# Layer-norm transposes of the convolution branch rebuilt around strided block transposes and GpSimd DMAs, plus an ordering constraint on the start of the forgetting-attention task

A Trainium2 kernel in Tile, reviewed for correctness before it was run.

## The reference

~~~python
import math
import jax, jax.numpy as jnp
from jax import lax
import numpy as np
D_MODEL = 1024
BATCH = 1
SEQ = 512
DEPTH = 1
CHUNK = 64
Q_BLOCK = 128
MEM_LEN = 256
HEAD_DIM = 64
BR_W = 512
N_BRANCH = 4
A_HEADS = BR_W // (2 * HEAD_DIM)
F_HEADS = BR_W // HEAD_DIM
CONV_W = BR_W
CONV_K = 31
SC_W = BR_W
SC_K = 3
IN_COLS = 3 * BR_W + (3 * BR_W + F_HEADS) + 2 * CONV_W + 3 * SC_W
X_HEADS = 4
X_HEAD_DIM = 128
X_W = X_HEADS * X_HEAD_DIM
D_FF = 2816
FFN_K = 3
EPS = 1e-6
kernel_name = "hybrid_parallel_gated_streaming_encoder"
def _rms_norm(x, g):
    xf = x.astype(jnp.float32)
    y = xf * lax.rsqrt(jnp.mean(xf * xf, axis=-1, keepdims=True) + EPS)
    return (y * g.astype(jnp.float32)).astype(x.dtype)
def _layer_norm(x, g, b):
    xf = x.astype(jnp.float32)
    mu = jnp.mean(xf, axis=-1, keepdims=True)
    var = jnp.mean(jnp.square(xf - mu), axis=-1, keepdims=True)
    y = (xf - mu) * lax.rsqrt(var + EPS)
    return (y * g.astype(jnp.float32) + b.astype(jnp.float32)).astype(x.dtype)
def _dwconv_causal(x, w):
    K, C = w.shape
    return lax.conv_general_dilated(x, w[:, None, :].astype(x.dtype), window_strides=(1,),
                                    padding=[(K - 1, 0)], dimension_numbers=('NWC', 'WIO', 'NWC'),
                                    feature_group_count=C)
def _diff_attention(q, k, v, lam, t_pos):
    B, S, H = q.shape[:3]
    nb = S // Q_BLOCK
    scale = HEAD_DIM ** -0.5
    qb = q.reshape(B, nb, Q_BLOCK, H, 2, HEAD_DIM).transpose(1, 0, 2, 3, 4, 5)
    tq = t_pos.reshape(nb, Q_BLOCK)
    k_chunk = t_pos // CHUNK
    def one(args):
        q_blk, tq_blk = args
        s = jnp.einsum('bqhcd,bkhcd->bhcqk', q_blk, k, preferred_element_type=jnp.float32) * scale
        mask = k_chunk[None, :] <= (tq_blk // CHUNK)[:, None]
        p = jax.nn.softmax(jnp.where(mask, s, -jnp.inf), axis=-1)
        a = p[:, :, 0] - lam * p[:, :, 1]
        return jnp.einsum('bhqk,bkhe->bqhe', a.astype(v.dtype), v)
    o = lax.map(one, (qb, tq))
    return o.transpose(1, 0, 2, 3, 4).reshape(B, S, H, 2 * HEAD_DIM)
def _forgetting_attention(q, k, v, log_f, t_pos):
    B, S, H = q.shape[:3]
    nb = S // Q_BLOCK
    scale = HEAD_DIM ** -0.5
    c = jnp.cumsum(log_f.astype(jnp.float32), axis=1)
    c_k = c.transpose(0, 2, 1)
    qb = q.reshape(B, nb, Q_BLOCK, H, HEAD_DIM).transpose(1, 0, 2, 3, 4)
    cb = c.reshape(B, nb, Q_BLOCK, H).transpose(1, 0, 3, 2)
    tq = t_pos.reshape(nb, Q_BLOCK)
    def one(args):
        q_blk, c_blk, tq_blk = args
        s = jnp.einsum('bqhd,bkhd->bhqk', q_blk, k, preferred_element_type=jnp.float32) * scale
        s = s + c_blk[..., None] - c_k[:, :, None, :]
        mask = t_pos[None, :] <= tq_blk[:, None]
        p = jax.nn.softmax(jnp.where(mask, s, -jnp.inf), axis=-1)
        return jnp.einsum('bhqk,bkhd->bqhd', p.astype(v.dtype), v)
    o = lax.map(one, (qb, cb, tq))
    return o.transpose(1, 0, 2, 3, 4).reshape(B, S, H * HEAD_DIM)
def setup_inputs(seed: int = 0) -> dict:
    key = jax.random.key(seed)
    ks = iter(jax.random.split(key, 48))
    L, D = DEPTH, D_MODEL
    def nrm(shape, scale):
        return jax.random.normal(next(ks), shape, jnp.float32) * scale
    def gain(shape):
        return 1.0 + nrm(shape, 0.05)
    return {
        "x": nrm((BATCH, SEQ, D), 1.0),
        "mem": nrm((BATCH, MEM_LEN, D), 1.0),
        "norm_mix_pre": gain((L, D)),
        "norm_mix_post": gain((L, D)),
        "w_in": nrm((L, D, IN_COLS), D ** -0.5),
        "b_fgt": 2.0 + nrm((L, F_HEADS), 0.1),
        "lam_q1": nrm((L, HEAD_DIM), 0.1),
        "lam_k1": nrm((L, HEAD_DIM), 0.1),
        "lam_q2": nrm((L, HEAD_DIM), 0.1),
        "lam_k2": nrm((L, HEAD_DIM), 0.1),
        "diff_norm": gain((L, 2 * HEAD_DIM)),
        "b_glu": nrm((L, 2 * CONV_W), 0.02),
        "conv_dw": nrm((L, CONV_K, CONV_W), CONV_K ** -0.5),
        "conv_dw_b": nrm((L, CONV_W), 0.02),
        "conv_ln_g": gain((L, CONV_W)),
        "conv_ln_b": nrm((L, CONV_W), 0.02),
        "sc_w": nrm((L, SC_K, SC_W), SC_K ** -0.5),
        "w_branch": nrm((L, N_BRANCH, BR_W, D), BR_W ** -0.5),
        "w_gate": nrm((L, D, N_BRANCH * D), D ** -0.5),
        "b_gate": nrm((L, N_BRANCH * D), 0.02),
        "w_out": nrm((L, D, D), D ** -0.5),
        "norm_x_pre": gain((L, D)),
        "norm_x_post": gain((L, D)),
        "norm_mem": gain((L, D)),
        "w_xq": nrm((L, D, X_W), D ** -0.5),
        "w_xkv": nrm((L, D, 2 * X_W), D ** -0.5),
        "w_xo": nrm((L, X_W, D), X_W ** -0.5),
        "norm_ffn_pre": gain((L, D)),
        "norm_ffn_post": gain((L, D)),
        "w_up": nrm((L, D, 2 * D_FF), D ** -0.5),
        "ffn_dw": nrm((L, FFN_K, 2 * D_FF), FFN_K ** -0.5),
        "ffn_dw_b": nrm((L, 2 * D_FF), 0.02),
        "w_down": nrm((L, D_FF, D), D_FF ** -0.5),
    }
def reference(x, mem, norm_mix_pre, norm_mix_post, w_in, b_fgt, lam_q1, lam_k1, lam_q2, lam_k2,
              diff_norm, b_glu, conv_dw, conv_dw_b, conv_ln_g, conv_ln_b, sc_w, w_branch, w_gate,
              b_gate, w_out, norm_x_pre, norm_x_post, norm_mem, w_xq, w_xkv, w_xo, norm_ffn_pre,
              norm_ffn_post, w_up, ffn_dw, ffn_dw_b, w_down):
    B, S, D = x.shape
    t_pos = jnp.arange(S, dtype=jnp.int32)
    sizes = [BR_W, BR_W, BR_W, BR_W, BR_W, BR_W, F_HEADS, 2 * CONV_W, SC_W, SC_W, SC_W]
    cuts = [int(v) for v in np.cumsum(sizes)[:-1]]
    for l in range(DEPTH):
        h = _rms_norm(x, norm_mix_pre[l])
        (a_q, a_k, a_v, f_q, f_k, f_v, f_g, c_u, s_x, s_b, s_c) = jnp.split(h @ w_in[l], cuts, axis=-1)
        lambda_init = 0.8 - 0.6 * math.exp(-0.3 * l)
        lam = (jnp.exp(jnp.sum(lam_q1[l].astype(jnp.float32) * lam_k1[l].astype(jnp.float32)))
               - jnp.exp(jnp.sum(lam_q2[l].astype(jnp.float32) * lam_k2[l].astype(jnp.float32))) + lambda_init)
        ya = _diff_attention(a_q.reshape(B, S, A_HEADS, 2, HEAD_DIM), a_k.reshape(B, S, A_HEADS, 2, HEAD_DIM),
                             a_v.reshape(B, S, A_HEADS, 2 * HEAD_DIM), lam, t_pos)
        ya = (_rms_norm(ya, diff_norm[l]) * (1.0 - lambda_init)).reshape(B, S, BR_W)
        log_f = jax.nn.log_sigmoid(f_g.astype(jnp.float32) + b_fgt[l].astype(jnp.float32))
        yf = _forgetting_attention(f_q.reshape(B, S, F_HEADS, HEAD_DIM), f_k.reshape(B, S, F_HEADS, HEAD_DIM),
                                   f_v.reshape(B, S, F_HEADS, HEAD_DIM), log_f, t_pos)
        c_a, c_g = jnp.split(c_u + b_glu[l], 2, axis=-1)
        yc = _dwconv_causal(c_a * jax.nn.sigmoid(c_g), conv_dw[l]) + conv_dw_b[l]
        yc = jax.nn.silu(_layer_norm(yc, conv_ln_g[l], conv_ln_b[l]))
        ys = s_b * _dwconv_causal(s_c * s_x, sc_w[l])
        br = jnp.stack([ya, yf, yc, ys], axis=2)
        proj = jnp.einsum('bsnc,ncd->bsnd', br, w_branch[l])
        gates = jax.nn.sigmoid(h @ w_gate[l] + b_gate[l]).reshape(B, S, N_BRANCH, D)
        mixed = jnp.sum(gates * proj, axis=2) @ w_out[l]
        x = x + _rms_norm(mixed, norm_mix_post[l])
        hx = _rms_norm(x, norm_x_pre[l])
        m = _rms_norm(mem, norm_mem[l])
        xq = (hx @ w_xq[l]).reshape(B, S, X_HEADS, X_HEAD_DIM)
        xk, xv = jnp.split(m @ w_xkv[l], 2, axis=-1)
        xk = xk.reshape(B, MEM_LEN, X_HEADS, X_HEAD_DIM)
        xv = xv.reshape(B, MEM_LEN, X_HEADS, X_HEAD_DIM)
        sx = jnp.einsum('bqhd,bkhd->bhqk', xq, xk, preferred_element_type=jnp.float32) * (X_HEAD_DIM ** -0.5)
        px = jax.nn.softmax(sx, axis=-1).astype(xv.dtype)
        ox = jnp.einsum('bhqk,bkhd->bqhd', px, xv).reshape(B, S, X_W) @ w_xo[l]
        x = x + _rms_norm(ox, norm_x_post[l])
        hf = _rms_norm(x, norm_ffn_pre[l])
        u = _dwconv_causal(hf @ w_up[l], ffn_dw[l]) + ffn_dw_b[l]
        u_g, u_v = jnp.split(u, 2, axis=-1)
        yff = (jax.nn.silu(u_g) * u_v) @ w_down[l]
        x = x + _rms_norm(yff, norm_ffn_post[l])
    return x
_drawn_inputs = setup_inputs
def setup_inputs(seed=0):
    import zlib
    import numpy as np
    out = dict(_drawn_inputs(seed))
    spreads = {}
    factors = {'b_fgt': 40.664,
     'lam_q1': 200.0,
     'lam_k2': 200.0,
     'b_glu': 7.569,
     'conv_dw_b': 4.499,
     'conv_ln_g': 2.99,
     'conv_ln_b': 8.0,
     'b_gate': 8.0,
     'ffn_dw_b': 4.171,
     'diff_norm': 3.879,
     'lam_k1': 8.0}
    for name, (base, spread) in spreads.items():
        noise = np.random.default_rng([zlib.crc32(name.encode()), seed]).standard_normal(out[name].shape)
        drawn = base * np.exp(spread * noise) if base else spread * noise
        out[name] = __import__('jax').numpy.asarray(drawn.astype(out[name].dtype))
    for name, factor in factors.items():
        out[name] = (out[name] * factor).astype(out[name].dtype)
    return out
~~~

## The kernel before

This version passed the check below.

Parts that the change does not touch are left out, as marked.

~~~python
import math
from collections import deque
from contextlib import ExitStack
from types import SimpleNamespace
import concourse.bass as bass
import concourse.tile as tile
from concourse import mybir
from concourse._compat import with_exitstack
F32 = mybir.dt.float32
F32R = mybir.dt.float32r
AF = mybir.ActivationFunctionType
ALU = mybir.AluOpType
AX = mybir.AxisListType
PSUM = bass.MemoryType.PSUM
DRAM = bass.MemoryType.DRAM
P = 128
S = 512
D = 1024
NT = S // P
NK = D // P
BR = 512
HD = 64
MEM = 256
DFF = 2816
NF = DFF // P
EPS = 1e-6
WB = 2 * 520
LINE = 256
HALF_SHIFT = 16
BIG = -float(2.0 ** 100)
LAMBDA_INIT = 0.8 - 0.6 * math.exp(-0.3 * 0)
O_AQ, O_AK, O_AV, O_FQ, O_FK, O_FV, O_FG = 0, 512, 1024, 1536, 2048, 2560, 3072
O_CA, O_CG, O_SX, O_SB, O_SC = 3080, 3592, 4104, 4616, 5128
class Background:
# ... lines 35 to 37 left out
    def add(self, gen, name):
        self.queue.append([name, gen, 0.0])
    def step(self, task):
        try:
            cost, wait = next(task[1])
# ... lines 43 to 58 left out
def hybrid_layer(ctx: ExitStack, tc: tile.TileContext, a: dict, out: bass.AP):
    nc = tc.nc
    V, A, G, PE, SP = nc.vector, nc.scalar, nc.gpsimd, nc.tensor, nc.sync
    gp = ctx.enter_context(tc.tile_pool(name="g", bufs=1))
    psum = ctx.enter_context(tc.tile_pool(name="ps", bufs=4, space=PSUM))
    dram = ctx.enter_context(tc.tile_pool(name="dr", bufs=1, space=DRAM))
    turn_of = SimpleNamespace(n=0, shared=True)
    def bank(tag=None):
# ... lines 67 to 69 left out
        return psum.tile([P, 512], F32, tag=tag, name=f"ps_{tag}", bufs=2)
# ... lines 71 to 76 left out
    ident = gp.tile([P, P], F32, name="ident")
# ... lines 78 to 80 left out
    nhalf = gp.tile([P, 8], F32, name="nhalf")
# ... lines 82 to 84 left out
    small = {n: gp.tile([P, k], F32, name=n) for n, k in (("lam", 1), ("bfg", 8), ("s_dn", 1))}
    ht_tiles = [gp.tile([P, NK, S], F32R, tag=n, name=n) for n in ("hth", "htl")]
    w_tiles, w_used = {}, {"wh": 0, "wl": 0}
    def space(pool, name, n):
        if n:
            pool.tile([P, n // 4], F32, name=name)
    for i in range(8):
        n = ("wh", "wl")[i % 2]
        w_tiles[n, i // 2] = gp.tile([P, WB], F32R, tag=f"{n}{i // 2}", name=n)
        if i == 0:
            small.update((n, gp.tile([P, k], F32, name=n)) for n, k in (("s_b_gate", 32), ("s_b_glu", 8), ("s_ln_g", 4)))
        elif i < 6:
            n = ("fz_raw", "fz", "fe", "fu", "fd")[i - 1]
            small[n] = gp.tile([P, NT * 8], F32, name=n)
# ... lines 99 to 101 left out
    small.update((n, gp.tile([P, k], F32, name=n)) for n, k in (("cq", NT * 8), ("s_ln_b", 4)))
    space(gp, "gap7", 160)
    def weights_tile(kind):
        i = w_used[kind]
        w_used[kind] += 1
        return w_tiles.pop((kind, i), None) or gp.tile([P, WB], F32R, tag=f"{kind}{i % 4}", name=kind)
    def split(ps, hi, lo, scale=None):
        if scale is None:
            A.copy(hi, ps)
            V.tensor_tensor(lo, ps, hi.bitcast(F32), ALU.subtract)
        else:
            A.activation(hi, ps, AF.Copy if isinstance(scale, float) else AF.Identity, scale=scale)
            V.scalar_tensor_tensor(lo, ps, scale, hi.bitcast(F32), ALU.mult, ALU.subtract)
    def same(ins):
        return ins
    def load_raw(src, shape, order=same, more=False):
# ... lines 118 to 124 left out
        else:
            raw = gp.tile([P, WB], F32, tag="wr", name="wr", bufs=2)
        t = raw[:, :n]
        order(SP.dma_start(t.rearrange("p (k c) -> p k c", k=shape[1]) if len(shape) == 3 else t, src))
        return raw, shape
    def split_weights(raw, shape, low=V, order=same, shift=0):
        n = int(math.prod(shape[1:]))
        hi, lo = weights_tile("wh"), weights_tile("wl")
# ... lines 133 to 139 left out
        return view(hi), view(lo)
    def load_weights(src, shape, low=V, order=same, shift=0, more=False):
        return split_weights(*load_raw(src, shape, more=more), low, order, shift)
    def cols(w, c0, n=P, k0=0, nk=NK):
# ... lines 144 to 192 left out
    def rstd_of(pool, parts, n=1):
        m = pool.tile([P, n], F32, tag="st_m", name="st_m", bufs=4)
        r = pool.tile([P, n], F32, tag="st_r", name="st_r", bufs=4)
# ... lines 196 to 200 left out
    def normed(pool, x_t, gain, y_t, ends=None):
        ms = pool.tile([P, 1], F32, tag="st_s", name="st_s", bufs=4)
# ... lines 203 to 218 left out
    def new_ht():
        if ht_tiles:
            return ht_tiles.pop(0), ht_tiles.pop(0)
        return (gp.tile([P, NK, S], F32R, tag="hth", name="hth"),
                gp.tile([P, NK, S], F32R, tag="htl", name="htl"))
    ht = new_ht()
    tc.swap_default_side()
    m1 = tc.tile_pool(name="m1", bufs=1)
    m1p = m1.__enter__()
    tc.swap_default_side()
    m2 = tc.tile_pool(name="m2", bufs=1)
    m2p = m2.__enter__()
    m2b = tc.tile_pool(name="m2b", bufs=1)
    m2bp = m2b.__enter__()
    def e4(dtype=F32):
        return m1p.tile([P, 2, S], dtype, tag="e", name="e", bufs=3)
# ... lines 235 to 239 left out
    gain_src = m2bp.tile([1, D], F32, tag="y8b", name="gain_src", bufs=2)
    keep(A.dma_start(gain_src, a["norm_mix_pre"]))
    gain_row = m1p.tile([P, D], F32, tag="pth", name="gain_row", bufs=2)
    keep(G.memset(gain_row[:, 512:], 0.0))
    ones = m1p.tile([P, P], F32, tag="fbias", name="ones", bufs=2)
# ... lines 245 to 250 left out
    xs = m1p.tile([P, NT, D], F32, tag="v", name="xs")
# ... lines 252 to 255 left out
    mask_a = gp.tile([P, S], F32, name="mask_a")
# ... lines 257 to 277 left out
    for i, plan in enumerate(plans):
        r_t = m1p.tile([P, P], F32, tag="fbias" if i == 2 else "ck", name=f"rows{i}", bufs=2)
# ... lines 280 to 294 left out
    for t in range(2):
        y_t = m1p.tile([P, D], F32, tag="ptl", name="nt", bufs=2)
        parts = [m1p.tile([P, 1], F32, tag=f"st_s{i}", name=f"st_s{i}", bufs=2) for i in range(2)]
# ... lines 298 to 306 left out
    wa = [m1p.tile([P, 6 * S], F32R, tag="qk", name="wa", bufs=2)[:, HALF_SHIFT:HALF_SHIFT + 4 * S].rearrange(
# ... lines 308 to 315 left out
    def gained(t, half):
        sl = slice(half * 512, half * 512 + 512)
        keep(V.scalar_tensor_tensor(y01[t][:, sl], xs[:, t, sl], r01[t], gain[half], ALU.mult, ALU.mult))
    def turn(t, half):
        ps = turned[t, half] = bank("av" if half else "tr")
        for k in range(4):
# ... lines 322 to 324 left out
    def high(t, half):
        keep(A.copy(place(t, half, 0), turned[t, half].rearrange("p (k c) -> p k c", k=4)))
    def low(t, half):
        keep(V.tensor_tensor(place(t, half, 1), turned[t, half].rearrange("p (k c) -> p k c", k=4),
                             place(t, half, 0).bitcast(F32), ALU.subtract))
# ... lines 330 to 368 left out
    for i in range(2):
        for p in range(3):
            first_half(i, p, w_g[i], glu[2:])
            if p == 2 - 2 * i:
                with tc.issue_after(casts[-1].ins):
                    y_t = normed(m1p, xs[:, 2 + i], gain, m1p.tile([P, D], F32, tag="ptl", name="nt", bufs=2))
                to_channels(y_t, ht, 2 + i)
    def pc(name, j=0, n=1):
        i, base = where[name]
        return par[i][:, base + j:base + j + n]
    def to_columns():
        for i, (r_t, n) in enumerate(rows):
            ps = bank("tr")
            transpose(ps[:, :n], r_t[:n, :], n)
            t = gp.tile([P, P], F32, name=f"par{i}")
# ... lines 384 to 398 left out
    class Sums:
        def __init__(self, w, pairs, tile, queue, name):
            self.w, self.tile, self.queue, self.held = w, tile, queue, {}
            self.pairs, self.dram = pairs, dram.tile([pairs * P, 2 * D], F32, name=name)
        def load(self, q):
            if q < self.pairs:
                self.held[q] = [self.tile() for _ in range(2)]
# ... lines 406 to 421 left out
    def load_parts(raw, parts):
        c = 0
        for x in parts:
            SP.dma_start(raw[:, c:c + x.shape[1]], x)
            c += x.shape[1]
    def activation_sums(x, z, eng):
        eng.tensor_tensor(x[:, 2], x[:, 1], z[:, 1], ALU.add)
        eng.tensor_tensor(x[:, 3], x[:, 0], x[:, 1], ALU.subtract)
        eng.tensor_tensor(x[:, 1], x[:, 2], x[:, 0], ALU.subtract)
        eng.tensor_tensor(z[:, 2], z[:, 0], x[:, 1], ALU.subtract)
    SEVEN = {(0, 0): (("M1", 0), ("M6", 1)), (0, 1): (("M5", 2), ("M7", 3)),
             (1, 0): (("M2", 0), ("M3", 2)), (1, 1): (("M4", 1),)}
# ... lines 434 to 437 left out
    def y8(dtype=F32R):
        return m2p.tile([P, 4, S], dtype, tag="y8", name="y8", bufs=2)
    def y8b():
        return m2bp.tile([P, 4, S], F32R, tag="y8b", name="y8b", bufs=2)
    acc = [m2p.tile([P, S], F32, tag=f"acc{m}", name=f"acc{m}") for m in range(NK)]
    y = {}
    def taps(dst, src, w, n):
        for k in range(n - 1):
            s = n - 1 - k
            ins = V.scalar_tensor_tensor(dst[:, s:], src[:, :S - s], w(k), dst[:, s:], ALU.mult, ALU.add)
        return ins
    conv_u, conv_y = y8(F32), y8(F32)
    def c_jobs():
        st = {}
        def done(j, part, ps):
            if part == 0:
                st[j] = e4()
                A.activation(st[j][:, 0], ps, AF.Identity, bias=half["glu"][:, j:j + 1], scale=0.5)
                return
            e = st.pop(j)
            A.activation(e[:, 1], ps, AF.Tanh, bias=half["glu"][:, 4 + j:5 + j], scale=0.5)
            V.scalar_tensor_tensor(conv_u[:, j], e[:, 1], 1.0, e[:, 0], ALU.add, ALU.mult)
            bg.add(conv_task(j), "conv")
        def body_second(hi, lo):
# ... lines 462 to 481 left out
    def lam_task():
# ... lines 483 to 491 left out
        A.activation(prods, prods, AF.Exp)
        V.tensor_tensor(lam, prods[:, 0:1], prods[:, 1:2], ALU.subtract)
        V.tensor_scalar(lam, lam, LAMBDA_INIT, None, ALU.add)
        yield 0.5, 0.0
    conv_ends = []
    def conv_task(j):
        n = 31
        dst, src = conv_y[:, j], conv_u[:, j]
        with tc.issue_after(conv_ends[j - 2]) if j > 1 else ExitStack():
            V.tensor_scalar(dst, src, pc("conv_dw", 30 * 4 + j), pc("conv_b", j), ALU.mult, ALU.add)
        yield 0.5, 0.0
        for k in range(n - 1):
            s = n - 1 - k
            ins = V.scalar_tensor_tensor(dst[:, s:], src[:, :S - s], pc("conv_dw", k * 4 + j), dst[:, s:],
                                         ALU.mult, ALU.add)
            if k == n - 2:
                conv_ends.append(ins.ins)
            yield 0.66, 0.0
    def conv_norm_task():
        xn = m1p.tile([P, 5, S], F32, tag="qk", name="xn", bufs=2)
        tok, chan = (dram.tile([S, S], F32, name=n) for n in ("conv_tok", "conv_chan"))
        def turn(rows, squares, src):
            for i in range(4):
                V.transpose(squares[:, i], src[:, i])
                yield 0.65, 0.0
            form = rows.rearrange("(b r) (j a c) -> a r j b c", r=32, a=4, c=32)
            for a in range(4):
                SP.dma_start(form[a], squares[a * 32:a * 32 + 32].rearrange("r j (b c) -> r j b c", c=32))
            yield 0.0, 4.0
            for i in range(4):
                SP.dma_start(xn[:, i], rows[i * P:(i + 1) * P, :])
            yield 0.0, 5.0
        yield 0.0, 2.0
        while len(conv_ends) < 4:
            yield 0.0, 0.5
        yield from turn(tok, conv_u, conv_y)
        for t in range(NT):
            st = m1p.tile([P, 6], F32, tag="bn6", name="bn6", bufs=2)
            mv = m1p.tile([P, 2], F32, tag="bn2", name="bn2", bufs=2)
            V.bn_stats(st, xn[:, t])
            V.bn_aggr(mv, st)
            r = rstd_of(m1p, [mv[:, 1:2]])
            V.tensor_scalar(xn[:, t], xn[:, t], mv[:, 0:1], r, ALU.subtract, ALU.mult)
            yield 1.5, 0.0
        yield from turn(chan, conv_y, xn)
        while "d" in y:
            yield 0.0, 2.0
        yield 0.0, 2.0
        y["c"] = (y8(), y8())
        for j in range(4):
            e = e4()
            A.activation(e[:, 0], xn[:, j], AF.Identity, bias=pc("ln_b", j), scale=pc("ln_g", j))
            A.activation(e[:, 1], xn[:, j], AF.Tanh, bias=half["ln_b"][:, j:j + 1], scale=half["ln_g"][:, j:j + 1])
            V.scalar_tensor_tensor(e[:, 0], e[:, 1], 1.0, e[:, 0], ALU.add, ALU.mult)
            split(e[:, 0], y["c"][0][:, j], y["c"][1][:, j], 0.5)
            yield 1.4, 1.0
    def d_jobs():
        y["d"] = (y8b(), y8b())
        for j in range(4):
# ... lines 551 to 556 left out
            def body_c(hi, lo, j=j, st=st):
# ... lines 558 to 560 left out
                V.tensor_tensor(e[:, 0], ps, e[:, 0], ALU.mult)
                V.tensor_scalar(e[:, 1], e[:, 0], pc("sc_w", 8 + j), None, ALU.mult)
                taps(e[:, 1], e[:, 0], lambda k: pc("sc_w", k * 4 + j), 3)
            def body_b(hi, lo, j=j, st=st):
                ps = bank()
# ... lines 566 to 572 left out
    def v_jobs(c0, dst):
        st = {}
        for kb in range(4):
            def body(hi, lo, kb=kb):
                if kb == 0:
                    st["ps"] = [bank() for _ in range(NT)]
                if kb == 3:
                    v = m1p.tile([P, 2, NT, BR], F32R, tag="v", name="v")
                    dst.append((v[:, 0], v[:, 1]))
                for t in range(NT):
                    sl = slice(t * P, (t + 1) * P)
                    for k in range(2):
                        kk = kb * 2 + k
                        mm3(st["ps"][t], ht[0][:, kk, sl], ht[1][:, kk, sl], hi[:, k], lo[:, k],
                            kk == 0, kk == NK - 1)
                    if kb == 3:
                        split(st["ps"][t], dst[0][0][:, t], dst[0][1][:, t])
            yield *cols(w_in, c0, BR, kb * 2, 2), body
    def qk_jobs(cq, ck, j, then):
        st = {}
        rows = (slice(0, HD), slice(HD, P))
        def body_q(hi, lo):
            qk = st["qk"] = m1p.tile([P, 6, S], F32R, tag="qk", name="qk", bufs=2)
            for c, r in enumerate(rows):
                G.memset(qk[rows[1 - c], 4 + c].bitcast(F32), 0.0)
            ps = bank()
            channel_major(ps, (hi, lo), ht)
            for c, r in enumerate(rows):
                A.copy(qk[r, c], ps[r])
                V.tensor_tensor(qk[rows[1 - c], c], ps[r], qk[r, c].bitcast(F32), ALU.subtract)
        def body_k(hi, lo):
            qk = st["qk"]
            ps = bank()
            channel_major(ps, (hi, lo), ht)
            for c, r in enumerate(rows):
                A.copy(qk[r, 2 + c], ps[r])
                A.copy(qk[rows[1 - c], 2 + c], ps[r])
                V.tensor_tensor(qk[r, 4 + c], ps[r], qk[r, 2 + c].bitcast(F32), ALU.subtract)
            then(qk)
        yield *cols(w_in, cq + j * P), body_q
        yield *cols(w_in, ck + j * P), body_k
    def scores(ps, qk, c, q0, w):
        q = slice(q0, q0 + P)
        matmul(ps[:, :w], qk[:, c, q], qk[:, 2 + c, :w], True, False)
        matmul(ps[:, :w], qk[:, c, q], qk[:, 4 + c, :w], False, True)
    def to_keys_major(e, n, pt_h, pt_l, local):
        ps = bank("tr")
# ... lines 620 to 623 left out
    def values(ps, terms, pt, half):
        n = 2 * half + 2
        for kt in range(n):
            q0 = P if kt == n - 1 else 0
            passes = terms(kt)
            for i, (v, p) in enumerate(passes):
                matmul(ps[:, half * 256 + q0:half * 256 + 256], v, pt[p][:, kt, q0:256],
                       kt == 0 and i == 0, kt == n - 1 and i == len(passes) - 1)
    def pt_tiles():
        return (m1p.tile([P, 4, 256], F32R, tag="pth", name="pth", bufs=2),
                m1p.tile([P, 4, 256], F32R, tag="ptl", name="ptl", bufs=2))
    def a_task(h, qk, v):
        es, pt, av = {}, None, None
        for step in range(6):
            if step in (3, 5):
                if av is None:
                    av = bank("av")
                vh, vl = (x[:, :, h * P:(h + 1) * P] for x in v[0])
                values(av, lambda kt: ((vh[:, kt], 0), (vh[:, kt], 1), (vl[:, kt], 0)), pt, step // 2 - 1)
            cost = 0.0
            if 1 <= step <= 4:
                if step in (1, 3):
                    pt = pt_tiles()
                to_keys_major(es.pop(step - 1)[:, 0], step, pt[0], pt[1], (step - 1) % 2)
                cost += 0.1 + 0.15 * step
            if step < 4:
                qt, w = step, (step + 1) * P
                e = es[qt] = e4()
                st = m1p.tile([P, 8], F32, tag="st8", name="st8", bufs=4)
                for c in range(2):
                    ps = bank("sc")
                    scores(ps, qk, c, qt * P, w)
                    V.tensor_tensor_reduce(e[:, c, :w], ps[:, :w], mask_a[:, S - w:], scale=1.0,
                                           scalar=-3.0e38, op0=ALU.add, op1=ALU.max,
                                           accum_out=st[:, c:c + 1])
                V.tensor_scalar(st[:, 2:4], st[:, 0:2], -HD ** -0.5, None, ALU.mult)
                for c in range(2):
                    A.activation(e[:, c, :w], e[:, c, :w], AF.Exp, bias=st[:, 2 + c:3 + c],
                                 scale=HD ** -0.5, accum_out=st[:, 4 + c:5 + c])
                V.reciprocal(st[:, 6:8], st[:, 4:6])
                V.tensor_scalar(st[:, 7:8], st[:, 7:8], lam, None, ALU.mult)
                A.activation(e[:, 1, :w], e[:, 1, :w], AF.Copy, scale=st[:, 7:8])
                V.scalar_tensor_tensor(e[:, 0, :w], e[:, 0, :w], st[:, 6:7], e[:, 1, :w], ALU.mult,
                                       ALU.subtract)
                cost += 0.6 + 0.0035 * w
            if step == 5:
                e = e4()
                A.copy(e[:, 0], av)
            yield cost, 3.5
        ps = bank("tr")
        for t in range(NT):
            transpose(ps[:, t * P:(t + 1) * P], e[:, 0, t * P:(t + 1) * P])
        A.activation(e[:, 1], ps, AF.Square, scale=1.0 / math.sqrt(P))
        ms = m1p.tile([P, NT], F32, tag="ms4", name="ms4", bufs=2)
        V.tensor_reduce(ms, e[:, 1].rearrange("p (t c) -> p t c", t=NT), AX.X, ALU.add)
        r = rstd_of(m1p, [ms], NT)
        V.tensor_tensor(e[:, 0].rearrange("p (t c) -> p t c", t=NT),
                        ps.rearrange("p (t c) -> p t c", t=NT),
                        r.unsqueeze(2).to_broadcast([P, NT, P]), ALU.mult)
        yield 1.5, 3.5
        ps2 = bank("tr")
        for t in range(NT):
            transpose(ps2[:, t * P:(t + 1) * P], e[:, 0, t * P:(t + 1) * P])
        if "a" not in y:
            y["a"] = (y8b(), y8b())
        split(ps2, y["a"][0][:, h], y["a"][1][:, h], half["dn"])
        yield 0.6, 0.0
    crows = dram.tile([8, S], F32, name="crows")
    cq = small["cq"].rearrange("p (t h) -> p t h", t=NT)
    def vf_jobs(dst):
        ps, held = {}, []
        groups = ((0, 256), (256, 520))
        def products(kb, tokens):
            hi, lo = held[kb]
            for t in tokens:
                sl = slice(t * P, (t + 1) * P)
                for k in range(2):
# ... lines 701 to 709 left out
        for kb in range(4):
            def body(hi, lo, kb=kb):
                held.append((hi, lo))
                if kb == 0:
                    dst.append(m1p.tile([P, NT, 8, 2, HD], F32R, tag="v", name="v"))
                    dst.append(small["fz_raw"].rearrange("p (t h) -> p t h", t=NT))
                    ps.update({(t, g): bank(("mm", "av")[g]) for t in range(2) for g in range(2)})
                products(kb, (0, 1))
# ... lines 718 to 730 left out
    def forget_gates(z_raw):
        def tmp(n):
            return small[n].rearrange("p (t h) -> p t h", t=NT)
        z, e, u, d = tmp("fz"), tmp("fe"), tmp("fu"), tmp("fd")
        V.tensor_tensor(z, z_raw, bfg.unsqueeze(1).to_broadcast([P, NT, 8]), ALU.add)
        V.scalar_tensor_tensor(d, z, -1.0, z, ALU.mult, ALU.max)
        A.activation(e, d, AF.Exp, scale=-1.0)
        V.tensor_scalar(u, e, 1.0, None, ALU.add)
        A.activation(d, u, AF.Ln)
        V.tensor_scalar(z, z, 0.0, None, ALU.min)
        V.tensor_tensor(z, z, d, ALU.subtract)
        V.tensor_scalar(d, u, -1.0, None, ALU.add)
        V.tensor_tensor(d, e, d, ALU.subtract)
        V.reciprocal(u, u)
        V.tensor_tensor(d, d, u, ALU.mult)
        V.tensor_tensor(z, z, d, ALU.subtract)
        row = e4()
        rz = e4()
        G.memset(rz[:8, 1], 1.0)
        pz = bank("sc")
        for kt in range(NT):
            transpose(pz[:8, kt * P:(kt + 1) * P], z[:, kt])
        A.mul(rz[:8, 0], pz[:8, :], HD ** 0.5)
        V.tensor_tensor_scan(row[:8, 0], rz[:8, 1], rz[:8, 0], 0.0, ALU.mult, ALU.add)
        G.dma_start(crows, row[:8, 0])
        pq = bank("tr")
        for t in range(NT):
            transpose(pq[:, t * 8:(t + 1) * 8], row[:8, 0, t * P:(t + 1) * P], 8)
        V.tensor_copy(cq, pq[:, :NT * 8].rearrange("p (t c) -> p t c", t=NT))
    f_steps = {-1: 6}
    def f_task(p, qk, v):
        f_steps[p] = 0
        while f_steps[p - 1] < 4:
            yield 0.0, 0.5
        ck = []
        for j in range(2):
            t = m1p.tile([P, S], F32, tag="ck", name="ck", bufs=2)
            G.dma_start(t, crows[2 * p + j:2 * p + j + 1, :].rearrange("a s -> (a s)").partition_broadcast(P))
            ck.append(t)
        yield 0.0, 2.0
        es, pts, av = {}, None, None
        for step in range(6):
            if step in (3, 5):
                if av is None:
                    av = [bank("av"), bank("av")]
                for j in range(2):
                    hl = v[0][:, :, 2 * p + j]
                    values(av[j], lambda kt: ((hl[:, kt], 0), (hl[:, kt], 1)), pts[j], step // 2 - 1)
            while step == 1 and f_steps[p - 1] < 6:
                yield 0.0, 0.5
            f_steps[p] = step + 1
            cost = 0.0
            if 1 <= step <= 4:
                if step in (1, 3):
                    pts = [pt_tiles() for _ in range(2)]
                e = es.pop(step - 1)
                for j in range(2):
                    to_keys_major(e[:, j], step, pts[j][0], pts[j][1], (step - 1) % 2)
                cost += 0.1 + 0.3 * step
            if step < 4:
                qt, w = step, (step + 1) * P
                e = es[qt] = e4()
                st = m1p.tile([P, 8], F32, tag="st8", name="st8", bufs=4)
                for j in range(2):
                    head = 2 * p + j
                    bias = m1p.tile([P, S], F32, tag="fbias", name="fbias", bufs=2)
                    G.tensor_scalar(bias[:, :w], ck[j][:, :w], -1.0, cq[:, qt, head:head + 1],
                                    ALU.mult, ALU.add)
                    G.affine_select(out=bias[:, w - P:w], in_=bias[:, w - P:w], pattern=[[-1, P]],
                                    compare_op=ALU.is_ge, fill=BIG, base=0, channel_multiplier=1)
                    ps = bank("sc")
                    scores(ps, qk, j, qt * P, w)
                    V.tensor_tensor_reduce(e[:, j, :w], ps[:, :w], bias[:, :w], scale=1.0,
                                           scalar=-3.0e38, op0=ALU.add, op1=ALU.max,
                                           accum_out=st[:, j:j + 1])
                V.tensor_scalar(st[:, 2:4], st[:, 0:2], -HD ** -0.5, None, ALU.mult)
                for j in range(2):
                    A.activation(e[:, j, :w], e[:, j, :w], AF.Exp, bias=st[:, 2 + j:3 + j],
                                 scale=HD ** -0.5, accum_out=st[:, 4 + j:5 + j])
                V.reciprocal(st[:, 6:8], st[:, 4:6])
                for j in range(2):
                    V.tensor_scalar(e[:, j, :w], e[:, j, :w], st[:, 6 + j:7 + j], None, ALU.mult)
                cost += 0.6 + 0.0038 * w
            yield cost, 4.5
        if "f" not in y:
            y["f"] = (y8(), y8())
        e = e4()
# ... lines 818 to 823 left out
    def gate_blocks(n, key, dst=lambda m: acc[m], last=None):
        for m0 in range(0, NK, 2):
            st = {}
            def body_g(hi, lo, m, st=st):
                ps = bank()
                channel_major(ps, (hi, lo), ht)
                e = m2p.tile([P, S], F32, tag="ge", name="ge", bufs=2)
                A.activation(e, ps, AF.Tanh, bias=half["gate"][:, n * 8 + m:n * 8 + m + 1], scale=0.5)
                st[m] = e
            def body_b(hi, lo, m0=m0, st=st):
                for i in range(2):
# ... lines 835 to 840 left out
                    else:
                        V.scalar_tensor_tensor(e, e, 1.0, ps, ALU.add, ALU.mult)
                        V.tensor_tensor(dst(m), acc[m], e, ALU.add)
                    if last is not None:
                        last(m)
            for i in range(2):
# ... lines 847 to 852 left out
    def kv_blocks(p):
        return qk_jobs(O_FQ, O_FK, p, lambda qk: bg.add(f_task(p, qk, vf), "f"))
    def mixer_jobs():
        yield from c_jobs()
        yield then(lambda: bg.add(lam_task(), "lam"))
        yield from d_jobs()
        yield then(lambda: bg.add(conv_norm_task(), "conv"))
        wide = m1p.tile([P, NT, D], F32, tag="v", name="wide")
        free = iter([wide[:, i] for i in (0, 1, 2, 3) * 2])
        ns.out_sums = out_sums = Sums(w_out, NK // 2, lambda: next(free), SP, "out_sums")
        steps = {5: (out_sums.load, 0), 6: (out_sums.load, 1), 9: (out_sums.add, 0), 10: (out_sums.store, 0),
                 11: (out_sums.add, 1)}
# ... lines 865 to 869 left out
        vj = v_jobs(O_AV, va)
        yield then(lambda: (out_sums.store(1), out_sums.load(2), out_sums.load(3)) and None)
        for f, q in ((out_sums.add, 2), (out_sums.add, 3)):
            yield next(vj)
            yield then(lambda f=f, q=q: f(q))
            yield then(lambda q=q: out_sums.store(q))
        yield from vj
        yield share(False)
        gc = gate_blocks(2, "c")
        for h, n in enumerate((0, 2, 4, 6)):
            yield from qk_jobs(O_AQ, O_AK, h, lambda qk, h=h: bg.add(a_task(h, qk, va), "a"))
            if n:
                yield then(lambda: bg.drain("conv"))
            for _ in range(n):
                yield next(gc)
        yield then(lambda: bg.drain("a"))
        yield from vf_jobs(vf)
        yield from kv_blocks(0)
        ga = gate_blocks(0, "a")
        for p in range(1, 4):
            yield from kv_blocks(p)
            for _ in range(4):
                yield next(ga)
        yield then(lambda: bg.drain("f"))
    def new_pool(name, right):
        if right:
            tc.swap_default_side()
        pool = tc.tile_pool(name=name, bufs=1, reuse_waits="tile")
# ... lines 898 to 903 left out
    def stage(tag, name):
        return ns.xm.tile([P, D], F32, tag=tag, name=name)
    def open_last_branch():
# ... lines 907 to 909 left out
        ns.mt = (ns.xm.tile([P, NK, MEM], F32R, tag="mth", name="mth"),
                 ns.xm.tile([P, NK, MEM], F32R, tag="mtl", name="mtl"))
        ns.kx = (ns.xm.tile([P, 4, MEM], F32R, name="kxh"), ns.xm.tile([P, 4, MEM], F32R, name="kxl"))
# ... lines 913 to 921 left out
    def mix_tile(tag, n, dtype=F32):
        return ns.mixp.tile([P, n, S // 2], dtype, tag=tag, name="mix")
# ... lines 924 to 955 left out
    def vx_jobs():
        st = {}
        for kb in range(4):
            def body(hi, lo, kb=kb):
                if kb == 0:
                    st["ps"] = [bank() for _ in range(2)]
                for t in range(2):
# ... lines 963 to 967 left out
                    if kb == 3:
                        if t == 0:
                            ns.vx = (ns.work.tile([P, 2, BR], F32R, tag="mix_u", name="vxh"),
                                     ns.xm.tile([P, 2, BR], F32R, tag="s2", name="vxl"))
# ... lines 972 to 980 left out
    def half_norm(ps, gain, dst, i):
        sl = slice(i * 512, (i + 1) * 512)
        ms = ns.work.tile([P, 1], F32, tag=f"pm{i}", name=f"pm{i}", bufs=4)
        junk = ns.work.tile([P, 512], F32, tag="junk", name="junk", bufs=2)
# ... lines 985 to 987 left out
    def norm_task(t, ms, scaled, src, gain, act):
# ... lines 989 to 994 left out
        y_t = normed(ns.work, ns.out[t], [gain], ns.work.tile([P, D], F32, tag="nt", name="nt", bufs=2), ns.normed)
# ... lines 996 to 998 left out
    def load_x(t):
        if t < NT:
            ns.x[t] = ns.work.tile([P, D], F32, tag="xin", name="xin", bufs=2)
            G.dma_start(ns.x[t], x_d[t * P:(t + 1) * P, :])
    def open_mix_out():
# ... lines 1004 to 1006 left out
        ns.out = [resp.tile([P, D], F32, name=f"res{t}") for t in range(NT)]
        ns.work_, ns.work = new_pool("work", False)
        ns.mix_u = ns.work.tile([P, 2, S], F32, tag="mix_u", name="mix_u")
        ns.wide = gp.tile([P, NK // 2, D], F32, tag="hth", name="wide")
# ... lines 1011 to 1016 left out
    def mix_out_jobs():
# ... lines 1018 to 1023 left out
        def load(n):
            while len(raws) < min(n, len(jobs)):
                phase, q, job = jobs[len(raws)]
                if ns.wide is None:
                    raw = gp.tile([P, WB], F32, tag="wr", name="wr", bufs=2)[:, :D]
# ... lines 1029 to 1033 left out
        def weights(n):
# ... lines 1035 to 1038 left out
            return [(hi[:, c], lo[:, c]) for c in cuts],
        def products(n, ws, name=None, tokens=range(2)):
            phase, q, job = jobs[n]
            todo = [(m, a, q, w) for (m, a), w in zip(SEVEN[phase, job], ws)]
# ... lines 1043 to 1052 left out
        def square(t, i, x):
            ms[t, i] = ns.work.tile([P, 1], F32, tag=f"pm{i}", name=f"pm{i}", bufs=4)
            junk = ns.work.tile([P, 512], F32, tag="junk", name="junk", bufs=2)
# ... lines 1056 to 1104 left out
    def open_cross():
        close(ns.mix_)
        ns.xp_, ns.xp = new_pool("xp", True)
        ns.xq = (ns.xp.tile([P, 4, S], F32R, name="xqh"), ns.xp.tile([P, 4, S], F32R, name="xql"))
        ns.pt = {}
        ns.xp_gap = True
    def cross_task(h, half):
# ... lines 1112 to 1117 left out
        st = ns.xp.tile([P, 8], F32, tag="st8", name="st8", bufs=4)
        e = ns.xp.tile([P, 2, MEM], F32, tag="xe", name="xe", bufs=5)
# ... lines 1120 to 1134 left out
        pt = tuple(ns.xp.tile([P, 2, 2 * P], F32R, tag=n, name=n, bufs=4) for n in ("pth", "ptl"))
# ... lines 1136 to 1175 left out
    def open_cross_out():
        ns.ox = (ns.xm.tile([P, 4, S], F32R, tag="mth", name="oxh"),
                 ns.xm.tile([P, 4, S], F32R, tag="mtl", name="oxl"))
# ... lines 1179 to 1182 left out
    def cross_out_jobs():
        held = []
        for b in range(4):
            def body(hi, lo, b=b):
# ... lines 1187 to 1189 left out
                for t in range(NT):
# ... lines 1191 to 1193 left out
                    ms, o = [], ns.work.tile([P, D], F32, tag="xin", name="o", bufs=2)
# ... lines 1195 to 1205 left out
    def open_ffn():
# ... lines 1207 to 1212 left out
        ns.quart = [(ns.fp.tile([P, 4, S // 2], F32, tag=f"qa{q}", name="qa"),
                     ns.fp.tile([P, 3, S // 2], F32, tag=f"qb{q}", name="qb")) for q in range(NF // 2)]
        ns.post = ns.fp.tile([P, D], F32, name="g_ffn")
        G.dma_start(ns.post, a["norm_ffn_post"][0].partition_broadcast(P))
    def up_jobs():
        st, held = {}, []
        def done(j, i, ps):
            if i == 0:
                st[j] = ns.fp.tile([P, 2, S], F32, tag="c", name="c", bufs=2)
# ... lines 1222 to 1224 left out
            if i == 1:
                th = ns.fp.tile([P, S], F32, tag="th", name="th")
# ... lines 1227 to 1233 left out
        for n in range(2 * NF):
            def body(hi, lo, n=n):
# ... lines 1236 to 1250 left out
                if n == 3:
# ... lines 1252 to 1255 left out
                    ns.sums = Sums(w_down, NF // 2, lambda: ns.fp.tile([P, D], F32, tag="dw", name="wp", bufs=4), A,
# ... lines 1257 to 1260 left out
    def down_jobs():
# ... lines 1262 to 1264 left out
        def load(n):
            while len(raws) < min(n, 2 * len(order)):
                (phase, q), job = order[len(raws) // 2], len(raws) % 2
                raw = ns.fp.tile([P, D], F32, tag="dw", name="dw", bufs=4)
# ... lines 1269 to 1273 left out
        def activations(phase, q):
            if (phase, q) == (0, 0):
                hi, lo = (gp.tile([P, WB], F32R, tag="wr", name="wr", bufs=2) for _ in range(2))
            elif (phase, q) == (1, pairs - 1):
                hi, lo = (ns.fp.tile([P, D], F32R, tag=f"qa{i}", name="a3") for i in range(2))
# ... lines 1279 to 1289 left out
        def weights(phase, q, job):
# ... lines 1291 to 1295 left out
            if (phase, job) == (1, 1):
                both = ns.fp.tile([P, D], F32R, tag=f"qa{q}", name="n4")
# ... lines 1298 to 1300 left out
            if (phase, q) == (1, pairs - 1):
                hi, lo = (ns.fp.tile([P, D], F32R, tag="dw", name="dwr", bufs=4) for _ in range(2))
# ... lines 1303 to 1305 left out
            return [(hi[:, i * half:(i + 1) * half], lo[:, i * half:(i + 1) * half]) for i in range(2)],
        def step(name, t, q, a, w, phase, cut=slice(0, S), ps=None):
            hi, lo = parts[phase, q]
            sl = slice(t * P, (t + 1) * P)
# ... lines 1310 to 1312 left out
        def pair_tile(tag):
            return ns.fp.tile([P, 2, S], F32, tag=tag, name="o", bufs=2)
        def square(x, i, pieces=1):
            n, ms = S // pieces, []
            for c in range(pieces):
                ms.append(ns.fp.tile([P, 1], F32, tag=f"pm{i}", name=f"pm{i}", bufs=4))
                A.activation(ns.fp.tile([P, S], F32, tag="th", name="junk")[:, :n], x[:, c * n:(c + 1) * n], AF.Square,
# ... lines 1320 to 1323 left out
        def middle(job):
            if job == 0:
                m1 = gp.tile([P, WB], F32, tag="wr", name="wr", bufs=2)
# ... lines 1327 to 1334 left out
            z7 = parts["z7"] = ns.fp.tile([P, 2, S], F32, name="z7")
# ... lines 1336 to 1360 left out
        def ends():
# ... lines 1362 to 1378 left out
            spare = [ns.fp.tile([P, D], F32, tag="dw", name="o", bufs=4) for _ in range(2)]
            spare.append(gp.tile([P, WB], F32, tag="wr", name="wr", bufs=2)[:, :D])
            with tc.manual_schedule(engines={e.engine for e in (PE, V, A, G)}):
                for name, t, i, x in (("M4", 0, 0, z7), ("M4", 1, 0, z7), ("M2", 0, 0, m1), ("M3", 0, 1, u),
# ... lines 1383 to 1387 left out
                    r = result(token, i, whole(name, t, x[:, t], pieces), o, pieces)
                    if waiting and (name, t) != ("M2", 1):
                        deque(waiting, 0)
                        waiting = None
# ... lines 1392 to 1429 left out
_INS = ['x', 'mem', 'norm_mix_pre', 'norm_mix_post', 'w_in', 'b_fgt', 'lam_q1', 'lam_k1', 'lam_q2', 'lam_k2',
# ... lines 1431 to 1433 left out
def kernel(**inputs):
# ... lines 1435 to 1441 left out
    for name in _INS:
        v = _np.ascontiguousarray(inputs[name])
        arrays[f"in_{name}"] = v
        args[name] = nc.dram_tensor(f"in_{name}", v.shape, _mybir.dt.from_np(v.dtype), kind="ExternalInput").ap()
    out = nc.dram_tensor("out_0", (1, S, D), _mybir.dt.float32, kind="ExternalOutput").ap()
# ... lines 1447 to 1451 left out
~~~

## The change

The convolution branch must be turned to token-major for its layer norm and back to channel-major. The new code lets the 32x32 vector transposes write a strided layout, so each DRAM round trip moves contiguous 2 KB runs instead of 128-byte pieces. Those DMAs move from the SP queue, which carries the weight loads, to the GpSimd queue. The first forgetting-attention task also holds its first vector reductions behind the low-half subtract of the next query block, so the main stream gets that result sooner.

~~~diff
--- before.py
+++ after.py
@@ -508,41 +508,51 @@
                 conv_ends.append(ins.ins)
             yield 0.66, 0.0
     def conv_norm_task():
         xn = m1p.tile([P, 5, S], F32, tag="qk", name="xn", bufs=2)
-        tok, chan = (dram.tile([S, S], F32, name=n) for n in ("conv_tok", "conv_chan"))
-        def turn(rows, squares, src):
-            for i in range(4):
-                V.transpose(squares[:, i], src[:, i])
-                yield 0.65, 0.0
-            form = rows.rearrange("(b r) (j a c) -> a r j b c", r=32, a=4, c=32)
-            for a in range(4):
-                SP.dma_start(form[a], squares[a * 32:a * 32 + 32].rearrange("r j (b c) -> r j b c", c=32))
-            yield 0.0, 4.0
-            for i in range(4):
-                SP.dma_start(xn[:, i], rows[i * P:(i + 1) * P, :])
-            yield 0.0, 5.0
+        tok, chan = (dram.tile([P, NT * S], F32, name=n) for n in ("conv_tok", "conv_chan"))
         yield 0.0, 2.0
         while len(conv_ends) < 4:
             yield 0.0, 0.5
-        yield from turn(tok, conv_u, conv_y)
+        sq = conv_u.rearrange("p j c -> p (j c)").rearrange("p (b t j c) -> p j t b c", b=4, t=NT, j=4)
+        for j in range(4):
+            V.transpose(sq[:, j], conv_y[:, j].rearrange("p (t b c) -> p t b c", t=NT, b=4))
+            yield 0.65, 0.0
+        G.dma_start(tok, conv_u.rearrange("p j c -> p (j c)"))
+        yield 0.0, 4.0
+        form = tok.rearrange("(a r) (b x) -> b r a x", r=32, b=4)
+        for b in range(4):
+            G.dma_start(xn[b * 32:b * 32 + 32, :4], form[b])
+        yield 0.0, 5.0
+        tokens = xn[:, :4].rearrange("p a (t x) -> p t a x", t=NT)
+        sq = conv_y.rearrange("p j c -> p (j c)").rearrange("p (a j t c) -> p t a j c", a=4, j=4, t=NT)
         for t in range(NT):
             st = m1p.tile([P, 6], F32, tag="bn6", name="bn6", bufs=2)
             mv = m1p.tile([P, 2], F32, tag="bn2", name="bn2", bufs=2)
-            V.bn_stats(st, xn[:, t])
+            V.bn_stats(st, tokens[:, t])
             V.bn_aggr(mv, st)
             r = rstd_of(m1p, [mv[:, 1:2]])
-            V.tensor_scalar(xn[:, t], xn[:, t], mv[:, 0:1], r, ALU.subtract, ALU.mult)
+            V.tensor_scalar(tokens[:, t], tokens[:, t], mv[:, 0:1], r, ALU.subtract, ALU.mult)
             yield 1.5, 0.0
-        yield from turn(chan, conv_y, xn)
+        for t in range(NT):
+            V.transpose(sq[:, t], tokens[:, t].rearrange("p a (j c) -> p a j c", j=4))
+            yield 0.65, 0.0
+        G.dma_start(chan, conv_y.rearrange("p j c -> p (j c)"))
+        yield 0.0, 4.0
+        form = chan.rearrange("(b r) (a x) -> a r b x", r=32, a=4)
+        for a_ in range(4):
+            G.dma_start(xn[a_ * 32:a_ * 32 + 32, :4], form[a_])
+        yield 0.0, 5.0
+        turned_y = xn[:, :4].rearrange("p b (j t c) -> p j t b c", j=4, t=NT)
         while "d" in y:
             yield 0.0, 2.0
         yield 0.0, 2.0
         y["c"] = (y8(), y8())
         for j in range(4):
             e = e4()
-            A.activation(e[:, 0], xn[:, j], AF.Identity, bias=pc("ln_b", j), scale=pc("ln_g", j))
-            A.activation(e[:, 1], xn[:, j], AF.Tanh, bias=half["ln_b"][:, j:j + 1], scale=half["ln_g"][:, j:j + 1])
+            one, two = (e[:, i].rearrange("p (t b c) -> p t b c", t=NT, b=4) for i in range(2))
+            A.activation(one, turned_y[:, j], AF.Identity, bias=pc("ln_b", j), scale=pc("ln_g", j))
+            A.activation(two, turned_y[:, j], AF.Tanh, bias=half["ln_b"][:, j:j + 1], scale=half["ln_g"][:, j:j + 1])
             V.scalar_tensor_tensor(e[:, 0], e[:, 1], 1.0, e[:, 0], ALU.add, ALU.mult)
             split(e[:, 0], y["c"][0][:, j], y["c"][1][:, j], 0.5)
             yield 1.4, 1.0
     def d_jobs():
@@ -587,8 +597,9 @@
                             kk == 0, kk == NK - 1)
                     if kb == 3:
                         split(st["ps"][t], dst[0][0][:, t], dst[0][1][:, t])
             yield *cols(w_in, c0, BR, kb * 2, 2), body
+    query_ends = {}
     def qk_jobs(cq, ck, j, then):
         st = {}
         rows = (slice(0, HD), slice(HD, P))
         def body_q(hi, lo):
@@ -598,9 +609,10 @@
             ps = bank()
             channel_major(ps, (hi, lo), ht)
             for c, r in enumerate(rows):
                 A.copy(qk[r, c], ps[r])
-                V.tensor_tensor(qk[rows[1 - c], c], ps[r], qk[r, c].bitcast(F32), ALU.subtract)
+                low = V.tensor_tensor(qk[rows[1 - c], c], ps[r], qk[r, c].bitcast(F32), ALU.subtract)
+            query_ends[cq, j] = low.ins
         def body_k(hi, lo):
             qk = st["qk"]
             ps = bank()
             channel_major(ps, (hi, lo), ht)
@@ -767,8 +779,10 @@
             t = m1p.tile([P, S], F32, tag="ck", name="ck", bufs=2)
             G.dma_start(t, crows[2 * p + j:2 * p + j + 1, :].rearrange("a s -> (a s)").partition_broadcast(P))
             ck.append(t)
         yield 0.0, 2.0
+        while p == 0 and (O_FQ, 1) not in query_ends:
+            yield 0.0, 0.5
         es, pts, av = {}, None, None
         for step in range(6):
             if step in (3, 5):
                 if av is None:
@@ -799,11 +813,12 @@
                     G.affine_select(out=bias[:, w - P:w], in_=bias[:, w - P:w], pattern=[[-1, P]],
                                     compare_op=ALU.is_ge, fill=BIG, base=0, channel_multiplier=1)
                     ps = bank("sc")
                     scores(ps, qk, j, qt * P, w)
-                    V.tensor_tensor_reduce(e[:, j, :w], ps[:, :w], bias[:, :w], scale=1.0,
-                                           scalar=-3.0e38, op0=ALU.add, op1=ALU.max,
-                                           accum_out=st[:, j:j + 1])
+                    with tc.issue_after(query_ends[O_FQ, 1]) if p + step == 0 else ExitStack():
+                        V.tensor_tensor_reduce(e[:, j, :w], ps[:, :w], bias[:, :w], scale=1.0,
+                                               scalar=-3.0e38, op0=ALU.add, op1=ALU.max,
+                                               accum_out=st[:, j:j + 1])
                 V.tensor_scalar(st[:, 2:4], st[:, 0:2], -HD ** -0.5, None, ALU.mult)
                 for j in range(2):
                     A.activation(e[:, j, :w], e[:, j, :w], AF.Exp, bias=st[:, 2 + j:3 + j],
                                  scale=HD ** -0.5, accum_out=st[:, 4 + j:5 + j])
~~~

## The check

The check is the build for the chip, then a run in the instruction-level simulator with its race detector on. The run must end, and the outputs must be finite and agree with the reference within bounds. The ways it can end:

A. it passes
B. a data race: two accesses to the same memory (SBUF, PSUM or DRAM) that nothing orders, a PSUM bank conflict among them
C. a semaphore race: a wait that different increments can meet, or an increment or clear that is not ordered with a wait and can change what the wait sees
D. deadlock or hang: instructions wait on each other for ever, whether the build finds the cycle, the simulator stops, or the run times out
E. NaN or inf turns up in an output or on the way
F. wrong values: finite, but they differ from the reference by more than the check allows
G. a read of memory that was never written or still holds another tile's data, or an access out of bounds
H. the build refuses the kernel: no space, an operand or instruction that the hardware rules do not allow, or a check of the builder such as low-precision accumulation
I. the chip stops the program with an error

## The review, before the run

**Layout, outward.** `sq` views `conv_u` as (b t j c). Transpose j sends `conv_y[a*32+c, j, t*128+b*32+r]` to partition a*32+r, column (b,t,j,c). `tok` keeps that as (a r) × (b x), with x = (t j c) = 512. `form[b]` is [32, 4, 512], the shape of `xn[b*32:b*32+32, :4]`. So xn partition b*32+r holds, at (a,t,j,c), channel j*128+a*32+c of token t*128+b*32+r. `tokens[:, t]` is [P, 4, 128], which is all 512 channels of one token.

**Layout, back.** `sq[:, t]` of `conv_y` has strides a 512, j 128, c 1. The result is partition b*32+c, column (a,j,t,r). `form[a_]` puts it at partition a*32+c, block b, column (j,t,r). `turned_y[:, j]` reads (t,b,c) with strides 32, 512, 1, which is token order and matches the `e` views `one` and `two`. `pc("ln_g", j)` still indexes channel j*128+p. Correct.

**Unwritten reads.** All four blocks of `xn` are filled by four DMAs on disjoint 32-partition ranges. The fifth block is neither written nor read. The four transposes of each pass cover all 2048 columns before the flat DMA reads them.

**Ordering of conv_u and conv_y.** Transpose 0 now writes across every block of `conv_u`, not only block 0. `while len(conv_ends) < 4` ensures that every tap reading `conv_u` is already traced, so Tile sees the WAR. The second pass overwrites `conv_y` after the first pass has read it, also in traced order. `y["c"]` takes both y8 slots only after the `tok` and `chan` DMAs, the last users, complete.

**DRAM write then read on one queue.** Two DMAs on one queue are not ordered by the queue, as the Trainium skill's DMA page says. `tok` and `chan` are pool tiles, so Tile adds the completion wait. `crows` is already written and read by GpSimd DMAs in the same way. Descriptor counts are small: about 128 runs per DMA.

**Trace timing of conv_norm_task.** The yields are the same as before: 4×0.65, 4.0, 5.0, 4×1.5, 4×0.65, 4.0, 5.0. The first write of `xn` therefore falls at the same place among the "qk" tiles (bufs=2), and the later "e" tiles keep their order too.

**query_ends.** The key is `(cq, j)`. `kv_blocks(1)` gives `(O_FQ, 1)`, and its body_q is the next body after `kv_blocks(0)`. `bg.drain("f")` comes after all the kv blocks, so the wait loop ends. The loop precedes the lookup `query_ends[O_FQ, 1]`, so there is no KeyError.

**Cycle check.** The edge goes from a later-traced reduce to an earlier-traced subtract. That subtract needs the second qk slot, last held by an attention task already finished by `bg.drain("a")`. It also needs weight slots of `vf_jobs`, whose products are already traced. It needs none of the first f task's "sc", "ck", "e" or "fbias" tiles. `low.ins` has the same form as `ins.ins` in `conv_task`.

**PSUM.** Nothing changes in banks or accumulation flags. The two score tiles fit the two "sc" banks while they wait.

**Numerics.** `bn_stats` sees the same 512 values permuted, so only rounding moves. The in-place `tensor_scalar` has identical input and output patterns, so a two-port mode is harmless.

**Least trust.** `V.bn_stats(st, tokens[:, t])` now has two free dims (4×128), and `V.transpose` has three on each side. Both were two-dimensional operands before. If either builder or simulator handles only [P, F], the result is a refusal or statistics over 128 values. The engine streams elements in pattern order. The transpose's innermost run is exactly 32, and the bn_stats total is the same 512 as before. Three free dims also fit the 4-D operand layout. `bn_aggr`, the activations and `tensor_scalar` have no such question.

Chances: A 70%, B 3%, C 1%, D 6%, E 1%, F 6%, G 2%, H 10%, I 1%.

Forecast: A

## The result

The version passed the check. It also gave the right result on a Trainium2 chip.

## Which parts matter

Each of these was run through the same check:

- the change without its part at lines 512 to 523 (from `tok, chan = (dram.tile([S, S], F32, name=n) for n in ("conv_tok", "con`) of the kernel before: gave wrong values ("output 0 (1, 512, 1024): relative error 5.118e-01 (under 2e-2 is asked for); farthest at (0, 101, 968): 2.634681224822998 for -3.2162516117095947")

## Why

**The DRAM scratch shape.** The change declares `tok, chan = (dram.tile([P, NT * S], F32, name=n) for n in ("conv_tok", "conv_chan"))`. The flat write puts partition p in row p, 2048 elements long. In `form = tok.rearrange("(a r) (b x) -> b r a x", r=32, b=4)`, a is then 4 and x is 512, so `form[b]` is [32, 4, 512], the shape of the destination slice of `xn`.

The run with old lines 512 to 523 kept decides how much rests on this. Those lines hold the old `dram.tile([S, S], ...)` and `turn`, which the new code no longer calls, so the shape is the only effective difference. That run gave wrong values with a relative error of 5.118e-01, not a refusal.

With [512, 512] the same `rearrange` strings still divide evenly: a becomes 16 and x becomes 128. The element count stays 32 × 2048 per DMA, so the mismatch of dimensions went through. If elements pair up in flat order, run 4a+t on partition b*32+r holds channel group a of token b*128 + (r%4)*32 + 8t + r//4, where t*128 + b*32 + r was meant. Position 101 (t=0, b=3, r=5) then receives token 417.

Each slot still holds all 512 channels of one token, so the statistics stay sound and everything stays finite. The return trip does not undo the permutation and permutes channels as well, so values meet the wrong token and the wrong `ln_g` and `ln_b`.

**The strided transposes.** `sq[:, j]` and its source both run in (t, b, c) order with an innermost run of 32, so each 32×32 block stays whole. `tokens[:, t]` has four runs of 128 and is one token. `turned_y[:, j]` reads (t, b, c) with strides 32, 512 and 1, which is token order. Iterating b before t in one view only would permute tokens just as silently (not run).

**DRAM write, then read.** Both DMAs now leave from GpSimd. The Trainium skill's page on DMA bandwidth and descriptors says the same queue does not order them. `tok` and `chan` are pool tiles, so Tile supplies the completion wait. Memory outside its tracking would have lost that (not run).

**Reuse of `conv_u` and `conv_y`.** Transpose 0 already writes across all blocks of `conv_u`. `while len(conv_ends) < 4` comes first, so all taps that read `conv_u` precede it in the code and Tile orders the overwrite after them. Starting after the first conv task alone would destroy inputs of the others (not run).

**The ordering edge.** In code order the low-half subtract of `(O_FQ, 1)` comes first and the two step-0 reduces of task 0 come later. The reduces wait for the subtract, both on the vector engine. The subtract writes into the second "qk" slot, which task 0 does not hold; its weights and its PSUM bank are further inputs, and the pass shows that none of them closes a cycle. Naming `(O_FQ, 2)` instead would point at a tile that needs the slot task 0 still reads, which is a cycle (not run). The loop `while p == 0 and (O_FQ, 1) not in query_ends` guarantees that the key exists, and `bg.drain("f")` follows all key and value blocks.

**What stays open.** Only the scratch declaration and the removal of `turn` were left out in a run. Nothing shown separates the ordering edge, the move to GpSimd or the strided `bn_stats` from the rest. No timing is shown.

## On a chip

This version gave the right result on a Trainium2 chip, so a correctness doubt beyond the simulator is closed for that run, though not for every timing. Open is speed: by the Trainium skill's page on SBUF, DMAs issued from GpSimd can wait for descriptors while the vector engine runs a two-port mode, and the four round-trip phases now depend on that.

## The review in hindsight

The forecast was right. The deciding step was carrying one element through both round trips: "`form[b]` is [32, 4, 512], the shape of `xn[b*32:b*32+32, :4]`", and then the matching read through `turned_y`. The run with the old scratch shape shows that the numbers hang on this, since it built and gave finite wrong values.

The ordering steps were also closed by lines of code: `conv_ends` for the overwrite of `conv_u`, pool tiles for the DRAM dependency, and the second "qk" slot for the new edge.

The review put least trust in `V.bn_stats(st, tokens[:, t])` and the three-dimensional `V.transpose` operands. The pass settles both: the build accepted them and the values agreed. That doubt was fair, because nothing printed states how many free dimensions those instructions take. What the review left unsaid is that a wrong scratch shape need not be refused.

## What to carry to other kernels

When a kernel turns data through a DRAM scratch tile, check the scratch tile's declared shape together with every `rearrange` string on it. A [512, 512] tile in place of [128, 2048] still divided evenly, still built, and gave finite wrong values. Work one element with general indices (position 0 can land right in a wrong layout) from its source partition and column through both trips, and compare dimensions on the two sides of each DMA, not only element counts.
